# A change to a kernel

A Trainium2 kernel in Tile for eight cores. Each change is traced through the code before it is run; then its result is given, and at the end why.

## The inputs

From the reference program:

~~~python
D_MODEL = 2048
BATCH = 1
SEQ = 256
DEPTH = 1
CHUNK = 64
Q_BLOCK = 128
ROPE_THETA = 10000.0
EPS = 1e-6
DA_HEADS = 8
DA_HEAD_DIM = 128
DA_V_DIM = 2 * DA_HEAD_DIM
DA_QK_WIDTH = DA_HEADS * 2 * DA_HEAD_DIM
DA_WIDTH = DA_HEADS * DA_V_DIM
RW_HEAD_DIM = 64
RW_HEADS = D_MODEL // RW_HEAD_DIM
RW_WIDTH = RW_HEADS * RW_HEAD_DIM
RW_DECAY_RANK = max(32, int(round(math.sqrt(D_MODEL) * 1.8 / 32)) * 32)
RW_AAA_RANK = max(32, int(round(math.sqrt(D_MODEL) * 1.8 / 32)) * 32)
RW_GATE_RANK = max(32, int(round(0.6 * D_MODEL ** 0.8 / 32)) * 32)
RW_GN_EPS = 1e-5 * RW_HEAD_DIM
RW_TOTAL = 3 * RW_WIDTH + RW_DECAY_RANK + RW_AAA_RANK + RW_GATE_RANK
D_FF = -(-8 * D_MODEL // (3 * 256)) * 256
OFF_DA_Q = 0
OFF_DA_K = OFF_DA_Q + DA_QK_WIDTH
OFF_DA_V = OFF_DA_K + DA_QK_WIDTH
OFF_RW = OFF_DA_V + DA_WIDTH
OFF_GATE = OFF_RW + RW_TOTAL
N_IN = OFF_GATE + 2 * D_MODEL
kernel_name = "hybrid_diffattn_rwkv7_gated_block"
~~~

The reference program's inputs, by name, type and shape, before any split over the cores:

~~~text
x: bfloat16 [1, 256, 2048]
w_in: bfloat16 [1, 2048, 16832]
b_gate: bfloat16 [1, 4096]
g_mix_pre: bfloat16 [1, 2048]
g_mix_post: bfloat16 [1, 2048]
g_ffn_pre: bfloat16 [1, 2048]
g_ffn_post: bfloat16 [1, 2048]
da_lambda_q: bfloat16 [1, 2, 128]
da_lambda_k: bfloat16 [1, 2, 128]
da_subln_g: bfloat16 [1, 256]
rw_mu: bfloat16 [1, 6592]
rw_w0: bfloat16 [1, 2048]
rw_w_up: bfloat16 [1, 96, 2048]
rw_a0: bfloat16 [1, 2048]
rw_a_up: bfloat16 [1, 96, 2048]
rw_g_up: bfloat16 [1, 256, 2048]
rw_k_k: bfloat16 [1, 2048]
rw_k_a: bfloat16 [1, 2048]
rw_r_k: bfloat16 [1, 32, 64]
rw_ln_w: bfloat16 [1, 2048]
rw_ln_b: bfloat16 [1, 2048]
w_branch_a: bfloat16 [1, 2048, 2048]
w_branch_b: bfloat16 [1, 2048, 2048]
w_out: bfloat16 [1, 2048, 2048]
w_ffn_in: bfloat16 [1, 2048, 11264]
w_ffn_out: bfloat16 [1, 5632, 2048]
~~~

## The kernel

This version passes the check below. Parts that the changes do not touch are left out, as marked.

~~~python
import math
import numpy as np
import ml_dtypes
import concourse.bass as bass
from concourse import mybir
from contextlib import ExitStack
ACT = mybir.ActivationFunctionType
ALU = mybir.AluOpType
AX = mybir.AxisListType
BF = mybir.dt.bfloat16
F32 = mybir.dt.float32
ALL8 = ("core_a", "core_b", "hbm")
def input_shard_spec():
    c3 = (None, None, ALL8)
    c2 = (None, ALL8)
    return {
        "w_branch_a": c3, "w_branch_b": c3, "w_out": (None, ALL8, None), "w_ffn_out": c3,
        "rw_w_up": c3, "rw_a_up": c3, "rw_g_up": c3,
        "rw_w0": c2, "rw_a0": c2, "rw_k_k": c2, "rw_k_a": c2,
        "rw_r_k": (None, ALL8, None), "rw_ln_w": c2, "rw_ln_b": c2,
        "g_ffn_post": c2,
    }
# ... lines 23 to 47 left out
    data = np.concatenate([a.astype(np.float32) for _, a in parts], 1).astype(ml_dtypes.bfloat16)
    return data, offs
def kernel(tc, ins, outs):
    nc = tc.nc
    V, S, G, PE, SY = nc.vector, nc.scalar, nc.gpsimd, nc.tensor, nc.sync
    out = outs[0]
    mm = PE.matmul
    P = 128
    with tc.sbuf_pool(name="cst", bufs=1) as cp, \
# ... lines 57 to 61 left out
        def acc_tile(name):
            return pacc.tile([P, 2, 256], F32, name=name, tag="acc")
        def rw_tile(name, shape=(P, 512), dt=F32):
            return prw.tile(list(shape), dt, name=name, tag="rw")
        def at_tile(name, shape=(P, 512), dt=F32):
            return pat.tile(list(shape), dt, name=name, tag="at")
# ... lines 68 to 72 left out
        xt = p1.tile([P, 2, 2048], BF, name="xt", tag="big")
        LOW = ap.tile([P, 8, 256], BF, name="LOW", tag="LOW")
        cont = ap.tile([P, 4096], BF, name="cont", tag="cont")
# ... lines 76 to 79 left out
        OA = ap.tile([P, 2, 8, 256], BF, name="OA", tag="OA")
        NW = 8
        def wtile(name):
            return wp.tile([P, 16, 256], BF, name=name, tag="w", bufs=NW)
        data, offs = _consts()
        cst_d = nc.inline_tensor(data, name="cst_tab")
        cst = cp.tile([P, data.shape[1]], BF, name="cst")
        def C(n):
            o, w = offs[n]
            return cst[:, o:o + w]
        pra = p1.tile([16, 128], BF, name="pra")
        prm = p1.tile([P, 128], BF, name="prm")
        prm2 = p1.tile([36, 128], BF, name="prm2")
        pT2 = cp.tile([P, 36], F32, name="pT2")
        onesb = cp.tile([P, 128], BF, name="onesb")
# ... lines 95 to 105 left out
        W = ins["w_in"][0].rearrange("(k p) c -> p k c", p=P)
        wlow = ap.tile([P, 16, 128], BF, name="wlow", tag="wl")
        for i in range(2):
            SY.dma_start(out=wlow[:, i * 8:i * 8 + 8, :], in_=W[:, i * 8:i * 8 + 8, bass.ds(pid * 56 + 12288, 128)])
        def load_w_dyn(name, off, pieces=2):
            t = wtile(name)
            n = 16 // pieces
            for i in range(pieces):
                SY.dma_start(out=t[:, i * n:(i + 1) * n, :],
                             in_=W[:, i * n:(i + 1) * n, bass.ds(pid * 256 + off, 256)])
            return t
        def vrow(r, apv, n):
            G.dma_start(out=prm[r:r + n, :], in_=apv.rearrange("(r c) -> r c", c=128))
# ... lines 119 to 142 left out
        onesf = cp.tile([P, 128], F32, name="onesf")
        V.memset(onesf[:], 1.0)
        kcon = cp.tile([P, 4], F32, name="kcon")
# ... lines 146 to 149 left out
        mhalf = cp.tile([P, 16], F32, name="mhalf")
# ... lines 151 to 153 left out
        if True:
            sem_i = [0]
            def bcast(dst, src, pattern, acquire):
                s = cc.sems[sem_i[0]]
                sem_i[0] += 1
                inc = cc.remote_dma_broadcast_einops(dst, src, remote_sem=s, repeat=pattern)
                cc.wait_inc(s, inc, acquire=[acquire])
            man = ExitStack()
            man.enter_context(tc.manual_schedule(engines={mybir.EngineType.PE, mybir.EngineType.Activation, mybir.EngineType.DVE}))
            xg = p1.tile([P, 16, 256], BF, name="xg", tag="xg")
            gmT = cp.tile([P, 16], F32, name="gmT")
            S.preload_act_table_set("natural_log_exp_and_others")
            warm = at_tile("warm")
            def spin(n):
                for _ in range(n):
                    mm(warm[:, 0:128], onesb[:], onesb[:], start=True, stop=True)
            spin(22)
            pT = cp.tile([P, 128], F32, name="pT")
            def pv(j):
                return pT[:, j:j + 1]
            ss = cp.tile([P, 2], F32, name="ss")
            ss4 = cp.tile([P, 2, 4], F32, name="ss4")
            rstd = cp.tile([P, 2], F32, name="rstd")
            tsrc = {}
            KB = (0, 1, 2, 3)
            KO = [kb * 4 + i for kb in KB for i in range(4)]
# ... lines 180 to 182 left out
            for i, kb in enumerate(KB):
# ... lines 184 to 189 left out
                for t in range(2):
                    junk = p1.tile([P, 1024], BF, name="junk", tag="junk")
                    S.activation(junk[:, 0:512], xt[:, t, kb * 512:(kb + 1) * 512], ACT.Square, accum_out=ss4[:, t, i:i + 1])
            for i, k in enumerate(KO):
                if i < 15:
                    V.tensor_scalar(xg[:, k, :], tsrc[k], gmT[:, k:k + 1], None, ALU.mult)
                else:
                    S.activation(xg[:, k, :], tsrc[k], ACT.Copy, scale=gmT[:, k:k + 1])
            V.tensor_reduce(ss[:], ss4[:], AX.X, ALU.add)
            S.activation(rstd[:], ss[:], ACT.Ln, scale=1.0 / 2048, bias=kcon[:, 1:2])
            S.activation(rstd[:], rstd[:], ACT.Exp, scale=-0.5)
            S.preload_act_table_set("exp_and_others")
            spin(10)
            dg = cp.tile([P, 2, 128], F32, name="dg", tag="dg")
            def proj(ps, w, c0, lo=0, hi=16):
                for i in range(lo, hi):
                    k = KO[i]
                    mm(ps, w[:, k, c0:c0 + 128], xg[:, k, :], start=i == 0, stop=i == 15)
            lps = at_tile("lps", (P, 256))
            proj(lps[:], wlow, 0, 0, 8)
            spin(6)
            proj(lps[:], wlow, 0, 8, 16)
            for t in range(2):
                V.tensor_scalar(dg[:, t, :], eye, rstd[:, t:t + 1], None, ALU.mult)
# ... lines 214 to 216 left out
            dp = cp.tile([P, 32], F32, name="dp")
            V.tensor_scalar(dp[:, 0:6], pT[:, 48:54], -1.0, 1.0, ALU.mult, ALU.add)
            V.tensor_scalar(dp[:, 6:7], pT[:, 72:73], -1.0, 1.0, ALU.mult, ALU.add)
            rps = at_tile("rps", (P, 256))
            mm(rps[:], onesf[:], dg[:].rearrange("p a b -> p (a b)"), start=True, stop=True)
            rbc = cp.tile([P, 256], F32, name="rbc")
            V.tensor_copy(rbc[:], rps[:])
            def dv(j):
                return dp[:, j:j + 1]
            def shift_mix(dst, ps, mu, om, n=P, pm=None):
                pb = tp.tile([P, 258], BF, name="pb", bufs=3)
                pm = pm or tp.tile([P, 256], BF, name="pm", bufs=3)
                G.memset(pb[:, 1:2], 0.0)
                V.tensor_tensor(pb[:, 2:258], ps, rbc[:], ALU.mult)
                V.tensor_scalar(pm[:], pb[:, 1:257], mu, None, ALU.mult)
                V.scalar_tensor_tensor(dst, pb[0:n, 2:258], om[0:n], pm[0:n, :], ALU.mult, ALU.add)
            lowx = ap.tile([64, 256], BF, name="lowx")
            shift_mix(lowx[:], lps[:], pv(72), dv(6), 64, cp.tile([P, 256], BF, name="pml", tag="gpost"))
            bcast(LOW[0:64], lowx[:], "R p f -> S p R f", LOW[:])
            gpost = cp.tile([P, 256], BF, name="gpost", tag="gpost")
            SY.dma_start(out=gpost[:], in_=ins["g_ffn_post"][0:1].broadcast_to([P, 256]))
            wr = load_w_dyn("wr", 6144)
            wv = load_w_dyn("wv", 10240)
            SY.dma_start(out=cst[:, 768:], in_=cst_d[:, 768:])
            lam_t = p1a.tile([P, 4, 128], BF, name="lam_t")
            SY.dma_start(out=lam_t[:, 0:2, :], in_=ins["da_lambda_q"][0:1].broadcast_to([P, 2, 128]))
            SY.dma_start(out=lam_t[:, 2:4, :], in_=ins["da_lambda_k"][0:1].broadcast_to([P, 2, 128]))
            SY.dma_start(out=gup[24:56, 0, :], in_=gu[0:32, :])
            SY.dma_start(out=gup[0:56, 1:5, :], in_=gu[32:256, :].rearrange("(s p) c -> p s c", p=56))
            wq = load_w_dyn("wq", 0)
            wkk = load_w_dyn("wkk", 2048)
            xow = ap.tile([32, 2048], BF, name="xow", tag="wl")
# ... lines 249 to 253 left out
            def load_w_st(name, src):
                t = wtile(name)
                sv = src.rearrange("(k p) c -> p k c", p=P)
                for i in range(2):
                    SY.dma_start(out=t[:, i * 8:(i + 1) * 8, :], in_=sv[:, i * 8:(i + 1) * 8, :])
                return t
            wba = load_w_st("wba", ins["w_branch_a"][0])
            wbb = load_w_st("wbb", ins["w_branch_b"][0])
            wo_t = wtile("wo")
            wo = wo_t[:].rearrange("p a b -> p (a b)").rearrange("p (k c) -> p k c", k=2)
            wov = ins["w_out"][0].rearrange("(k p) c -> p k c", p=P)
            for i in range(2):
                SY.dma_start(out=wo[:, :, i * 1024:(i + 1) * 1024], in_=wov[:, :, i * 1024:(i + 1) * 1024])
            FI = ins["w_ffn_in"][0].rearrange("(k p) c -> p k c", p=P)
# ... lines 268 to 278 left out
            V.tensor_scalar(dp[:, 12:14], pT[:, 60:62], 0.5, None, ALU.mult)
            V.tensor_scalar(dp[:, 14:16], pT[:, 60:62], -0.5, 1.0, ALU.mult, ALU.add)
            V.tensor_scalar(dp[:, 20:22], pT[:, 75:77], 0.8, None, ALU.mult)
            rx = p1.tile([P, 2, 256], BF, name="rx")
            kx = p1.tile([P, 2, 256], BF, name="kx")
            vx = p1.tile([P, 2, 256], BF, name="vx")
            thl = p1a.tile([P, 2, 256], BF, name="thl")
            kk = p1a.tile([P, 512], BF, name="kk", tag="kk")
            sq = p1.tile([P, 512], BF, name="sq", tag="sq")
# ... lines 288 to 296 left out
            thw = p1a.tile([P, 512], F32, name="thw", tag="thw")
            tha = p1a.tile([P, 512], BF, name="tha", tag="tha")
# ... lines 299 to 318 left out
            nn = p1.tile([P, 512], F32, name="nn", tag="nn")
# ... lines 320 to 323 left out
            L = p1a.tile([P, 512], F32, name="L", tag="L")
# ... lines 325 to 327 left out
            rn = p1a.tile([P, 512], BF, name="rn", tag="rn")
            Gp = p1.tile([P, 512], BF, name="Gp", tag="Gp")
            Gm = p1.tile([P, 512], BF, name="Gm")
            Gx = p1.tile([P, 512], BF, name="Gx", tag="Gx")
            GC = cp.tile([P, 8], F32, name="GC")
# ... lines 333 to 338 left out
            pr = p1.tile([P, 1024], BF, name="pr", tag="junk")[:, 0:516].rearrange("p (a b) -> p a b", a=2)
            def evac_r(f, a):
                G.memset(pr[:, f, 1:2], 0.0)
                V.tensor_tensor(pr[:, f, 2:258], a[:, 0, :], rbc[:], ALU.mult)
            Kz = p1.tile([P, 2, 512], BF, name="Kz")
            Bz = p1.tile([P, 2, 512], BF, name="Bz")
            G.memset(Bz[:], 0.0)
            G.memset(Kz[:], 0.0)
            an = p1a.tile([P, 512], BF, name="an")
            G.tensor_scalar(an[:], tha[:], -0.5, -0.5, ALU.mult, ALU.add)
            ak = p1a.tile([P, 512], BF, name="ak")
# ... lines 350 to 357 left out
            AR = p1.tile([P, 4, 2, 128], BF, name="AR")
            def v4(t):
                return t[:].rearrange("p (a b) -> p a b", b=128)
# ... lines 361 to 365 left out
            for p in range(2):
                sl = slice(64 * p, 64 * p + 64)
                kz_ = V.tensor_tensor(Kz[sl, p, :], kp[sl, :], Gm[sl, :], ALU.mult)
            mask_us = C("ups").unsqueeze(1).broadcast_to([P, 4, 128])
            mask_ui = C("upi").unsqueeze(1).broadcast_to([P, 4, 128])
            mask_lo = C("lo").unsqueeze(1).broadcast_to([P, 4, 128])
            mask_bd = C("bd").unsqueeze(1).broadcast_to([P, 2, 128])
            ABK = p1.tile([P, 8, 4, 128], BF, name="ABK", tag="big")
            ABs, AKs, ABr, AKr = ([ABK[:, 2 * j + T] for T in range(2)] for j in range(4))
            Wc = p1.tile([P, 2, 4, 64], BF, name="Wc", tag="Gp")
            Uu = p1.tile([P, 2, 4, 64], BF, name="Uu", tag="Gx")
            Vz = p1.tile([P, 2, 2, 2, 128], BF, name="Vz")
            G.memset(Vz[:], 0.0)
            Khz = p1.tile([P, 2, 2, 2, 128], BF, name="Khz")
            Bhz = p1.tile([P, 2, 2, 2, 128], BF, name="Bhz")
            G.memset(Khz[:], 0.0)
            G.memset(Bhz[:], 0.0)
            Vu = p1.tile([P, 2, 2, 128], BF, name="Vu")
            Z01 = [tp.tile([P, 4, 128], BF, name=f"Z{T}") for T in range(2)]
            scale = 128 ** -0.5
            cr = p1.tile([P, 256], BF, name="cr")
            sr = p1.tile([P, 256], BF, name="sr")
            vt = p1.tile([P, 2, 256], BF, name="vt")
            ros = [p1.tile([P, 2, 256], BF, name=f"ro{i}") for i in range(2)]
            qr, kr = ros
            gate = [ap.tile([P, 2, 256], BF, name=f"gate{i}") for i in range(2)]
            late = []
            def gate_act():
                while late:
                    dst, gp = late.pop(0)
                    S.activation(gp[:], gp[:], ACT.Exp, scale=-1.0)
                    S.activation(gp[:], gp[:], ACT.Ln, bias=onesf[:, 0:1])
                    S.activation(dst, gp[:], ACT.Exp, scale=-1.0)
            def fillgen():
                for i, w in enumerate((wq, wkk)):
                    a = acc_tile(f"qk{i}")
                    for f in range(2):
                        for k in range(16):
                            mm(a[:, f, :], w[:, k, f * 128:(f + 1) * 128], xg[:, k, :], start=k == 0, stop=k == 15)
                            if k < 15 or f == 0:
                                yield
                    if i == 0:
                        with tc.issue_after((kz_).ins):
                            V.tensor_tensor(cr[:], C("cos"), rbc[:], ALU.mult)
                            V.tensor_tensor(sr[:], C("sin"), rbc[:], ALU.mult)
                    ro = ros[i]
                    rb = tp.tile([P, 2, 256], BF, name="rb", bufs=1)
                    qb = tp.tile([P, 2, 256], BF, name="qb", bufs=1)
# ... lines 414 to 416 left out
                    V.tensor_tensor(rb[64:128], qb[0:64], sr[0:64].unsqueeze(1).broadcast_to([64, 2, 256]), ALU.mult)
                    V.tensor_tensor(ro[:], ro[:], rb[:], ALU.add)
                    yield
                for t in range(2):
                    a = acc_tile(f"vv{t}")
                    for k in range(16):
                        mm(a[:, 0, :], xg[:, k, t * 128:(t + 1) * 128], wvv[:, k, :], start=k == 0, stop=k == 15)
# ... lines 424 to 427 left out
                for i, w in enumerate((wga, wgb)):
                    for f in range(2):
                        a = acc_tile(f"g{i}{f}")
                        for k in range(16):
                            mm(a[:, 0, :], w[:, k, f * 128:(f + 1) * 128], xg[:, k, :], start=k == 0, stop=k == 15)
                            if k < 15:
                                yield
                        gp = p1a.tile([P, 256], F32, name=f"gp{i}{f}", tag="tha" if f == 0 else "rn") if i == 0 else p1.tile([P, 256], F32, name=f"gp{i}{f}")
                        V.tensor_tensor(gp[:], a[:, 0, :], rbc[:], ALU.mult)
                        V.tensor_scalar(gp[:], gp[:], pT2[:, 32 + 2 * i + f:33 + 2 * i + f], -40.0, ALU.add, ALU.max)
                        late.append((gate[i][:, f, :], gp))
                        yield
            fg = fillgen()
            def fill(n):
                for _ in range(n):
                    if next(fg, 0) == 0:
                        break
            def amat(dst, Xz, T, part, mask):
                ps = rw_tile("amps", (P, 4, 128))
                for f in range(2):
                    for p in range(2):
                        o = f * 256 + T * 128
                        mm(ps[:, f * 2 + p, :], Xz[:, p, o:o + 128], AR[:, f * 2 + T, part, :], start=True, stop=True)
                V.tensor_tensor(dst, ps[:], mask, ALU.mult)
            def chunk_solve(T):
                amat(ABs[T], Bz, T, 0, mask_us)
# ... lines 454 to 458 left out
                XX = tp.tile([P, 4, 128], BF, name=f"XX{T}")
# ... lines 460 to 463 left out
                Z = Z01[T]
                yield
                XT = ABs[T]
                def av():
                    ps = rw_tile("avps", (P, 4, 64))
                    for f in range(2):
                        for p in range(2):
                            mm(ps[:, f * 2 + p, :], AKs[T][:, f * 2 + p, :], Vu[:, T, f, p * 64:p * 64 + 64], start=True, stop=True)
                    S.copy(Z[:, :, 64:128], ps[:])
# ... lines 473 to 475 left out
                def sqx(X, XT, lev):
                    nxt = nx = None
                    if lev < 5:
# ... lines 479 to 481 left out
                        nxt = tp.tile([P, 4, 128], BF, name=f"XT{T}")
                        S.copy(nxt[:], xtp[:])
                        if lev < 4:
# ... lines 485 to 487 left out
                            nx = tp.tile([P, 4, 128], BF, name=f"XX{T}")
                            S.copy(nx[:], xp[:])
                    return nxt, nx
                def addz(XT, Z, lev):
                    zps = rw_tile("zps", (P, 4, 128))
                    for h in range(4):
                        mm(zps[:, h, :], XT[:, h, :], Z[:, h, :], start=True, stop=True)
                    if lev < 5:
                        zn = tp.tile([P, 4, 128], BF, name=f"Z{T}")
                        V.tensor_tensor(zn[:], zps[:], Z[:], ALU.add)
                        return zn
                    V.tensor_tensor(Wc[:, T], zps[:, :, 0:64], Z[:, :, 0:64], ALU.add)
                    V.tensor_tensor(Uu[:, T], zps[:, :, 64:128], Z[:, :, 64:128], ALU.add)
                lev0 = 0
                if T == 0:
# ... lines 503 to 506 left out
                    vmix()
                    fill(6)
                    av()
                    fill(6)
                    Z = addz(XT, Z, 0)
                    yield
                    Z = addz(XT1, Z, 1)
                    yield
                    XT, XX = XT2, XX2_
                    lev0 = 2
                for lev in range(lev0, 6):
                    nxt, nx = sqx(XX, XT, lev)
                    Z = addz(XT, Z, lev)
                    XT, XX = nxt, nx
                    yield
            def rparts(T):
                for dst, Xz in ((AKr[T], Kz), (ABr[T], Bz)):
                    amat(dst, Xz, T, 1, mask_ui)
            xoT = cp.tile([P, 2, 16, 16], BF, name="xoT")
            xog = cp.tile([P, 2, 16, 16], BF, name="xog", tag="rbx")
            gpp = cp.tile([P, 16], F32, name="gpp")
            ll = cp.tile([P, 2, 128], F32, name="ll", tag="dg")
            l2 = cp.tile([P, 2], F32, name="l2")
            lam = cp.tile([P, 1], F32, name="lam")
            oaT = ap.tile([P, 2, 2, 128], BF, name="oaT")
            def lam_own():
                xops = at_tile("xops", (P, 16, 32), BF)
                for k in range(16):
                    PE.transpose(xops[:, k, :], xow[:, k * 128:(k + 1) * 128], eye[0:32, 0:32])
                S.copy(xoT[:].rearrange("p t f b -> p f t b"), xops[:].rearrange("p f (t b) -> p f t b", t=2))
                p2s = at_tile("p2s", (P, 36))
                mm(p2s[:], prm2[:], eye[0:36, 0:36], start=True, stop=True)
                V.tensor_copy(pT2[:], p2s[:])
                lo_ = ExitStack()
                lo_.enter_context(tc.issue_after((kz_).ins))
                V.tensor_tensor(gpp[:], pT2[:, 0:16], pT2[:, 16:32], ALU.mult)
                for T in range(2):
                    V.tensor_tensor(xog[:, T], xoT[:, T], pT2[:, 16:32].unsqueeze(2).broadcast_to([P, 16, 16]), ALU.mult)
                V.tensor_tensor(ll[:], lam_t[:, 0:2, :], lam_t[:, 2:4, :], ALU.mult)
                V.tensor_reduce(l2[:], ll[:], AX.X, ALU.add)
                lo_.close()
                S.activation(l2[:], l2[:], ACT.Exp)
                V.tensor_tensor(lam[:], l2[:, 1:2], l2[:, 0:1], ALU.subtract)
                V.tensor_scalar(lam[:], lam[:], -0.2, None, ALU.add)
            def softmax(t):
                nk = 128 * (t + 1)
                sps = at_tile("sps", (P, 2, 256))
                for c in range(2):
                    mm(sps[:, c, 0:nk], qr[:, c, t * 128:(t + 1) * 128], kr[:, c, 0:nk], start=True, stop=False)
                    mm(sps[:, c, 0:nk], C("mL"), C("mR")[:, 256 - nk:256], start=False, stop=True)
                nb = tp.tile([P, 2], F32, name="nb")
                V.tensor_reduce(nb[:], sps[:, :, 0:nk], AX.X, ALU.max, negate=True)
                V.tensor_scalar(nb[:], nb[:], scale, None, ALU.mult)
                pe = tp.tile([P, 2, 256], F32, name="pe", bufs=1)
                sm = tp.tile([P, 2], F32, name="sm")
                yield
                for c in range(2):
                    S.activation(pe[:, c, 0:nk], sps[:, c, 0:nk], ACT.Exp, scale=scale, bias=nb[:, c:c + 1], accum_out=sm[:, c:c + 1])
                V.reciprocal(sm[:], sm[:])
                V.tensor_tensor(sm[:, 1:2], sm[:, 1:2], lam[:], ALU.mult)
                pd = tp.tile([P, 256], BF, name="pd")
                V.tensor_scalar(pe[:, 0, 0:nk], pe[:, 0, 0:nk], sm[:, 0:1], None, ALU.mult)
                V.scalar_tensor_tensor(pd[:, 0:nk], pe[:, 1, 0:nk], sm[:, 1:2], pe[:, 0, 0:nk], ALU.mult, ALU.add)
                yield
                tps = at_tile("ptps", (P, 2, 128), BF)
                pdT = tp.tile([P, 2, 128], BF, name="pdT")
                for b in range(t + 1):
                    PE.transpose(tps[:, b, :], pd[:, b * 128:(b + 1) * 128], eye)
                S.copy(pdT[:, 0:t + 1, :], tps[:, 0:t + 1, :])
                yield
                ops_ = at_tile("ops", (P, 256))
                for b in range(t + 1):
                    mm(ops_[:], pdT[:, b, :], vt[:, b, :], start=b == 0, stop=b == t)
                so = tp.tile([P, 1], F32, name="so")
                rs = tp.tile([P, 1], F32, name="rs")
                oj = tp.tile([P, 256], BF, name="oj", bufs=1)
                S.activation(oj[:], ops_[:], ACT.Square, accum_out=so[:])
                S.activation(rs[:], so[:], ACT.Ln, scale=1.0 / 256, bias=kcon[:, 0:1])
                S.activation(rs[:], rs[:], ACT.Exp, scale=-0.5)
                on = tp.tile([P, 256], BF, name="on", bufs=1)
                V.tensor_scalar(on[:], ops_[:], rs[:], None, ALU.mult)
                yield
                otp = at_tile("otp", (P, 2, 128), BF)
                for f in range(2):
                    PE.transpose(otp[:, f, :], on[:, f * 128:(f + 1) * 128], eye)
                for f in range(2):
                    S.activation(oaT[:, t, f, :], otp[:, f, :], ACT.Copy, scale=dv(20 + f))
                bcast(OA[:, t], oaT[:, t].rearrange("p a b -> p (a b)"), "R p f -> S p R f", OA[:, t])
                yield
            Gh = p1.tile([P, 512], BF, name="Gh")
            Kh = p1.tile([P, 512], BF, name="Kh", tag="Kh")
            Bh = p1.tile([P, 512], BF, name="Bh", tag="Bh")
            gT = p1.tile([P, 512], BF, name="gT")
            rkr = p1.tile([P, 512], BF, name="rkr")
            DG = p1.tile([P, 3, 2, 128], BF, name="DG")
            Gmm = p1.tile([P, 3, 2, 128], BF, name="Gmm")
            M1 = p1.tile([P, 3, 2, 128], BF, name="M1")
            def hats():
                V.tensor_tensor(Gh[:].rearrange("p (c t) -> p c t", t=64), Gm[:].rearrange("p (c t) -> p c t", t=64),
                                GC[:].unsqueeze(2).broadcast_to([P, 8, 64]), ALU.mult)
                V.tensor_tensor(Bh[:], kb_[:], Gh[:], ALU.mult)
                V.tensor_tensor(Kh[:], kp[:], Gh[:], ALU.mult)
            def hatz(src, dst):
                tps = rw_tile("tps", (P, 4, 128), BF)
                for T in range(2):
                    for f in range(2):
                        o = f * 256 + T * 128
                        PE.transpose(tps[:, T * 2 + f, :], src[:, o:o + 128], eye)
                for q in range(2):
                    sl = slice(64 * q, 64 * q + 64)
                    S.copy(dst[sl, q].rearrange("p a b c -> p (a b) c"), tps[sl])
            def lowgate():
                zg = at_tile("zg", (P, 2, 256))
                for f in range(2):
                    for s in range(5):
                        mm(zg[:, f, :], gup[:, s, f * 128:(f + 1) * 128], sgl[:, s, :], start=s == 0, stop=s == 4)
                S.copy(gT[:], zg[:].rearrange("p a b -> p (a b)"))
            def bonus():
                bv = p1a.tile([P, 512], BF, name="bv", tag="kk")
                bps = at_tile("bps")
                mm(bps[:], C("bd"), rkr[:], start=True, stop=True)
                V.tensor_tensor(bv[:], bps[:], vx[:].rearrange("p a b -> p (a b)"), ALU.mult)
                for f in range(2):
                    sl = slice(f * 256, f * 256 + 256)
                    V.scalar_tensor_tensor(bv[:, sl], bv[:, sl], pv(66 + f), gT[:, sl], ALU.add, ALU.mult)
                for f in range(2):
                    sl = slice(f * 256, f * 256 + 256)
                    V.tensor_scalar(gT[:, sl], gT[:, sl], pv(64 + f), None, ALU.mult)
                return bv
            ARv = AR[:].rearrange("p (f t) a b -> p t f a b", f=2)
            ST = [None, Gmm[:, 0]]
            def chunk_state(c):
                T, q = c // 2, c % 2
                ps = rw_tile("gps", (P, 2, 128))
                for f in range(2):
                    mm(ps[:, f, :], Khz[:, q, T, f, :], Vu[:, T, f, :], start=True, stop=False)
                    mm(ps[:, f, :], Bhz[:, q, T, f, :], Uu[:, T, 2 * f:2 * f + 2, :].rearrange("p a b -> p (a b)"), start=False, stop=True)
                V.tensor_tensor(Gmm[:, c], ps[:], mask_bd, ALU.mult)
                if c:
                    ps = rw_tile("mps", (P, 2, 128))
                    for f in range(2):
                        mm(ps[:, f, :], Wc[:, T, 2 * f:2 * f + 2, :].rearrange("p a b -> p (a b)"), Bhz[:, q, T, f, :], start=True, stop=False)
                        mm(ps[:, f, :], eye, DG[:, c, f, :], start=False, stop=True)
                    V.tensor_tensor(M1[:, c], ps[:], mask_bd, ALU.mult)
            def chain(c):
                ps = rw_tile("sps", (P, 2, 128))
                for f in range(2):
                    mm(ps[:, f, :], eye, Gmm[:, c, f, :], start=True, stop=False)
                    mm(ps[:, f, :], M1[:, c, f, :], ST[c][:, f, :], start=False, stop=True)
                sn = p1.tile([P, 2, 128], BF, name=f"S{c + 1}")
                V.tensor_copy(sn[:], ps[:])
                ST.append(sn[:])
            def pad(T):
                for dz, du in ((Wz2, Wc), (Uz2, Uu)):
                    dzf = dz[:, T].rearrange("p (f c) i -> p f (c i)", f=2)
                    duf = du[:, T].rearrange("p (f c) i -> p f c i", f=2)
                    S.copy(dzf[:, :, 0:64], duf[:, :, 0, :])
                    S.copy(dzf[:, :, 192:256], duf[:, :, 1, :])
            def rhat(T):
                ps = rw_tile("rhps", (P, 2, 128))
                for f in range(2):
                    for p in range(2):
                        mm(ps[:, f, :], Wz2[:, T, 2 * f + p, :], ABr[T][:, 2 * f + p, :], start=p == 0, stop=p == 1)
                V.tensor_tensor(Rh[:, T], ps[:], ARv[:, T, :, 1, :], ALU.add)
            vlt = p1.tile([P, 2, 2, 128], F32, name="vlt", tag="nn")
            ysqt = p1.tile([P, 2, 2, 128], BF, name="ysqt", tag="sq")
            def y_out(T):
                ysq = ysqt[:, T]
                yt = acc_tile(f"yt{T}")
                yv = yt[:, 0, :].rearrange("p (f t) -> p f t", f=2)
                for f in range(2):
                    yps = yv[:, f, :]
                    for p in range(2):
                        mm(yps, Vz[:, T, f, p, :], AKr[T][:, 2 * f + p, :], start=p == 0, stop=False)
                    mm(yps, Uz2[:, T, 2 * f, :], ABr[T][:, 2 * f, :], start=False, stop=False)
                    for q in range(2):
                        c = 2 * T + q
                        if c:
                            mm(yps[:, q * 64:q * 64 + 64], ST[c][:, f, :], Rh[:, T, f, q * 64:q * 64 + 64],
                               start=False, stop=False, skip_group_check=True)
                    mm(yps, Uz2[:, T, 2 * f + 1, :], ABr[T][:, 2 * f + 1, :], start=False, stop=True)
                S.activation(ysq, yv, ACT.Square)
                yield
                vps = at_tile("varps", (P, 2, 128))
                mm(vps[:], C("bd"), ysq, start=True, stop=True)
                vl = vlt[:, T]
                S.activation(vl, vps[:], ACT.Ln, scale=1.0 / 64, bias=kcon[:, 3:4])
                rg = p1.tile([P, 2, 128], BF, name=f"rg{T}")
                S.activation(rg[:], vl, ACT.Exp, scale=-0.5)
                V.tensor_tensor(rg[:], rg[:], glv[:, T], ALU.mult)
                ob = ap.tile([P, 2, 128], BF, name=f"ob{T}")
                V.tensor_tensor(ob[:], yv, rg[:], ALU.mult)
                V.tensor_tensor(ob[:], ob[:], prv[:, T], ALU.add)
                bcast(OB[:, T], ob[:].rearrange("p a b -> p (a b)"), "R p f -> S p R f", OB[:, T])
                yield
            mA = ap.tile([P, 2, 2, 128], BF, name="mA")
            m2 = ap.tile([P, 2, 2, 128], BF, name="m2")
            def branch_a(T, f):
                ts = slice(T * 128, T * 128 + 128)
                a = rw_tile(f"bra{T}{f}", (P, 2, 256))
                for k in range(16):
                    mm(a[:, 0, 0:128], wba[:, k, f * 128:f * 128 + 128], OA[:, T, k // 2, (k % 2) * 128:(k % 2) * 128 + 128], start=k == 0, stop=k == 15)
                V.tensor_tensor(mA[:, T, f, :], gate[0][:, f, ts], a[:, 0, 0:128], ALU.mult)
            def branch_b(T, only=None):
                ts = slice(T * 128, T * 128 + 128)
                for f in (range(2) if only is None else (only,)):
                    a = rw_tile(f"brb{T}{f}", (P, 2, 256))
                    for k in range(16):
                        mm(a[:, 0, 0:128], wbb[:, k, f * 128:f * 128 + 128], OB[:, T, k // 2, (k % 2) * 128:(k % 2) * 128 + 128], start=k == 0, stop=k == 15)
                    mB = tp.tile([P, 128], F32, name="mB", bufs=1)
                    V.tensor_tensor(mB[:], gate[1][:, f, ts], a[:, 0, 0:128], ALU.mult)
                    V.tensor_tensor(m2[:, T, f, :], mA[:, T, f, :], mB[:], ALU.add)
# ... lines 719 to 737 left out
            def rs16(st, name, T):
                ln = cp.tile([P, 16], F32, name=name + "l", tag="rsl")
                r_ = cp.tile([P, 16], F32, name=name)
                S.activation(ln[:], st[:], ACT.Ln, scale=1.0 / 2048, bias=kcon[:, 1:2])
                S.activation(r_[:], ln[:], ACT.Exp, scale=-0.5)
                return r_
            x1s = [None, None]
            def norm(T):
# ... lines 746 to 757 left out
                x1 = ap.tile([P, 16, 16], BF, name=f"x1{T}")
                r1x = r1[:].unsqueeze(1).broadcast_to([P, 16, 16])
                V.tensor_tensor(hg, sq2, r1x, ALU.mult)
                V.tensor_tensor(hg, hg, xog[:, T], ALU.add)
                bcast(H2[:, T], hg.rearrange("p a b -> p (a b)"), "R p f -> S p R f", H2[:, T])
                V.tensor_tensor(mg, mg, r1x, ALU.mult)
                V.tensor_tensor(x1[:], mg, xoT[:, T], ALU.add)
                S.activation(sq2, x1[:], ACT.Square)
                x1s[T] = x1
# ... lines 767 to 773 left out
            def vmix():
                for T in range(2):
                    S.copy(Z01[T][:, :, 0:64], tps[:, 2 * T:2 * T + 2, :].rearrange("p a (b c) -> p (a b) c", b=2))
                vps = at_tile("vps", (P, 4, 128))
                for T in range(2):
                    for f in range(2):
                        mm(vps[:, T * 2 + f, :], vx[:, f, T * 128:(T + 1) * 128], C("cen"), start=True, stop=True)
                S.copy(Vu[:].rearrange("p a b c -> p (a b) c"), vps[:])
            tps = rw_tile("tps", (P, 4, 128), BF)
            for T in range(2):
                for f in range(2):
                    PE.transpose(tps[:, T * 2 + f, :], AR[:, f * 2 + T, 0, :], eye)
            g0, g1 = chunk_solve(0), chunk_solve(1)
            next(g0)
            next(g0)
            a20 = acc_tile("a20")
            proj(a20[:, 0, :], wv, 0, 0, 14)
            next(g0)
            proj(a20[:, 0, :], wv, 0, 14, 16)
            shift_mix(vx[:, 0, :], a20[:, 0, :], pv(52), dv(4))
            evac_r(0, a00)
            evac_r(1, a01)
            a21 = acc_tile("a21")
            proj(a21[:, 0, :], wv, 128, 0, 8)
            next(g0)
            proj(a21[:, 0, :], wv, 128, 8, 16)
            shift_mix(vx[:, 1, :], a21[:, 0, :], pv(53), dv(5))
            man.close()
            man.enter_context(tc.manual_schedule(engines={mybir.EngineType.PE, mybir.EngineType.Activation}))
            Vzf = Vz[:].rearrange("p a b c d -> p (a b) (c d)")
            Vuf = Vu[:].rearrange("p a b c -> p (a b) c")
            fill(6)
            next(g0)
            G.tensor_copy(Vzf[:, :, 0:64], Vuf[:, :, 0:64])
            G.tensor_copy(Vzf[:, :, 192:256], Vuf[:, :, 64:128])
            Uz2 = p1a.tile([P, 2, 4, 128], BF, name="Uz2", tag="L")
            Wz2 = p1a.tile([P, 2, 4, 128], BF, name="Wz2", tag="thw")
            G.memset(Uz2[:], 0.0)
            G.memset(Wz2[:], 0.0)
            for c in (1, 2):
                for f in range(2):
                    G.tensor_scalar(DG[:, c, f, :], eye, GC[:, f * 4 + c:f * 4 + c + 1], None, ALU.mult)
            fill(6)
            next(g0)
            with tc.issue_after((kz_).ins):
                for f in range(2):
                    pm = tp.tile([P, 256], BF, name="pm", bufs=3)
                    V.tensor_scalar(pm[:], pr[:, f, 1:257], pv(48 + f), None, ALU.mult)
                    V.scalar_tensor_tensor(rx[:, f, :], pr[:, f, 2:258], dv(f), pm[:], ALU.mult, ALU.add)
                V.tensor_scalar(sgl[:], sgl[:], 0.5, 0.5, ALU.mult, ALU.add)
                hats()
                V.tensor_tensor(AR[:, :, 1, :], rx[:].rearrange("p f (t b) -> p (f t) b", b=128), v4(Gp), ALU.mult)
            fill(6)
            next(g0)
            lowgate()
            next(g0)
            lam_own()
            next(g1)
            fill(4)
            next(g0)
            fill(8)
            rparts(0)
            fill(4)
            next(g0)
            next(g1)
            hatz(Kh, Khz)
            hatz(Bh, Bhz)
            Rh = p1.tile([P, 2, 2, 128], BF, name="Rh", tag="Kh")
            colA.close()
            OB = ap.tile([P, 2, 8, 256], BF, name="OB", tag="cont")
            H2 = ap.tile([P, 2, 8, 256], BF, name="H2")
            R2 = ap.tile([P, 2, 8, 16], F32, name="R2")
            RX = [ap.tile([P, 8, 256], BF, name="RX0", tag="LOW"), ap.tile([P, 8, 256], BF, name="RX1", tag="wl")]
            x1d = [nc.dram_tensor(f"x1_all{T}", [128, 2048], BF) for T in range(2)]
            colO = ExitStack()
            cc = colO.enter_context(tc.collective(replica_groups=[list(range(8))], shared_outs=[
                OA[:], OB[:], RX[0][:], RX[1][:], H2[:], R2[:]], sems=10))
            sem_i[0] = 0
            pad(0)
            s0, s1 = softmax(0), softmax(1)
            fill(8)
            next(g1)
            rhat(0)
            chunk_state(0)
            for f in range(2):
                V.scalar_tensor_tensor(rkr[:, f * 256:(f + 1) * 256], rx[:, f, :], pv(62 + f), kp[:, f * 256:(f + 1) * 256], ALU.mult, ALU.mult)
            bv = bonus()
            glv = gT[:].rearrange("p (f t b) -> p t f b", f=2, b=128)
            prv = bv[:].rearrange("p (f t b) -> p t f b", f=2, b=128)
            y0, y1 = y_out(0), y_out(1)
            fill(6)
            next(y0)
            next(g1)
            fill(4)
            next(y0)
            next(s0)
            fill(4)
            next(s0)
            next(g1)
            fill(8)
            chunk_state(1)
            next(s0)
            fill(8)
            next(g1)
            next(s1)
            next(s0)
            fill(10)
            chain(1)
            next(s1)
            next(s0)
            fill(10)
            next(g1)
            rparts(1)
            fill(8)
            next(s1)
            gate_act()
            fill(10)
            next(s1)
            next(g1)
            pad(1)
            fill(10)
            gate_act()
            next(s1)
            fill(8)
            rhat(1)
            chunk_state(2)
            fill(100)
            gate_act()
            chain(2)
            branch_a(0, 0)
# ... lines 904 to 907 left out
            SRC0 = p1.tile([P, 16, 256], BF, name="SRC0", tag="xg")
            def nbuf(T):
                if T == 0:
                    return [SRC0[:, 8 + i, :].rearrange("p (a b) -> p a b", a=16) for i in range(4)]
                return [p2.tile([P, 16, 16], BF, name=f"nb{i}")[:] for i in range(4)]
            mix(0, SRC0[:, 0:8, :].rearrange("p s (f t) -> p s f t", t=16))
# ... lines 914 to 917 left out
            ph1.close()
            p2 = ph2.enter_context(tc.sbuf_pool(name="ph2", bufs=1, reuse_waits="tile"))
            tp = ph2.enter_context(tc.sbuf_pool(name="tp2", bufs=2, reuse_waits="tile"))
            SRC1 = p2.tile([P, 8, 16, 16], BF, name="SRC1")
            F1 = [p2.tile([P, 8, 4, 128], BF, name=f"F1{T}") for T in range(2)]
            F2 = [p2.tile([P, 8, 128], BF, name=f"F2{T}") for T in range(2)]
            F3 = [p2.tile([P, 9, 128], BF, name=f"F3{T}") for T in range(2)]
            Y = [p2.tile([P, 8, 258], BF, name=f"Y{t}") for t in range(2)]
# ... lines 926 to 933 left out
            w5 = p2.tile([P, 16, 2, 64], BF, name="w5")
            FO = ins["w_ffn_out"][0].rearrange("(r c) n -> r c n", c=704)
# ... lines 936 to 948 left out
            X1 = p2.tile([P, 2, 2048], BF, name="X1")
            def x1_out(T):
                x1t = p2.tile([16, 2048], BF, name=f"x1t{T}")
                for h in range(2):
                    xps = at_tile(f"x1ps{T}{h}", (16, 8, 128), BF)
                    for f in range(8):
                        PE.transpose(xps[:, f, :], x1s[T][:, h * 8 + f, :], eye)
                    V.tensor_copy(x1t[:, h * 1024:(h + 1) * 1024], xps[:].rearrange("p a b -> p (a b)"))
                bcast(x1d[T][:, :], x1t[:], "R p f -> S (R p) f", x1d[T][:, :])
                SY.dma_start(out=X1[:, T, :], in_=x1d[T][:, :])
            def dstage():
                colO.close()
                c_ = ph2.enter_context(tc.collective(replica_groups=[list(range(8))], shared_outs=shared, sems=10))
                sem_i[0] = 0
                return c_
            def glu(dst, gps, ups, r2g, r2u, n, shape):
                g = tp.tile([P, 256], F32, name="gg")
                sg = tp.tile([P, 256], BF, name="gs")
                u = tp.tile([P, 256], BF, name="uu")
                def v(t):
                    w = t[0:n, 0:shape * 128]
                    return w if shape == 1 else w.rearrange("p (a b) -> p a b", b=128)
                V.tensor_tensor(v(g), gps, r2g, ALU.mult)
                ls = S.activation(v(sg), v(g), ACT.Silu)
                V.tensor_tensor(v(u), ups, r2u, ALU.mult)
                V.tensor_tensor(dst, v(sg), v(u), ALU.mult)
                return ls
            def lg(i, gu_, k):
                if i < 4:
                    return wfi[i // 2][gu_][:, k, (i % 2) * 128:(i % 2) * 128 + 128]
                return w45[gu_][:, k, 64:192]
            def v16(ps):
                return ps.rearrange("p (a b) -> p a b", b=16)
            fo = [[p2.tile([P, 4, 128], BF, name=f"fo0{T}"), p2.tile([P, 128], BF, name=f"fo1{T}"), p2.tile([64, 128], BF, name=f"fo2{T}")] for T in range(2)]
            h2s = [H2[:, T].rearrange("p r (f t) -> p r f t", t=16) for T in range(2)]
            r2s = [R2[:, T].rearrange("p a b -> p (a b)") for T in range(2)]
            def ff_in(T, b):
                h2 = h2s[T]
                r2x = r2s[T].unsqueeze(1).broadcast_to([P, 2, 128])
                a = rw_tile(f"ff{T}{b}", (P, 2, 256))
                av = a[:].rearrange("p j (i t) -> p j i t", t=128)
                for i in range(2):
                    for j in range(2):
                        for k in range(16):
                            mm(v16(av[:, j, i, :]), lg(2 * b + i, j, k), h2[:, :, k, :], start=k == 0, stop=k == 15)
                    yield
                glu(fo[T][0][:, 2 * b:2 * b + 2, :], av[:, 0], av[:, 1], r2x, r2x, P, 2)
                yield
            def ff_z(T):
                h2, r2 = h2s[T], r2s[T]
                a = rw_tile(f"ffz{T}", (P, 2, 256))
                for j in range(2):
                    for k in range(16):
                        mm(v16(a[:, j, 0:128]), lg(4, j, k), h2[:, :, k, :], start=k == 0, stop=k == 15)
                for k in range(16):
                    mm(v16(a[:, 0, 128:256]), w5[:, k].rearrange("p a b -> p (a b)"), h2[:, :, k, :], start=k == 0, stop=k == 15)
                glu(fo[T][1][:], a[:, 0, 0:128], a[:, 1, 0:128], r2, r2, P, 1)
                return glu(fo[T][2][:], a[0:64, 0, 128:256], a[64:128, 0, 128:256], r2[0:64], r2[64:128], 64, 1)
            def f_ag1(T):
                bcast(F1[T][:].rearrange("p r t f -> p r (t f)"), fo[T][0][:].rearrange("p t f -> p (t f)"), "R p f -> S p R f", F1[T][:])
            def f_ag2(T):
                bcast(F2[T][:], fo[T][1][:], "R p f -> S p R f", F2[T][:])
                sm_ = cc.sems[sem_i[0]]
                sem_i[0] += 1
                inc = cc.remote_dma_broadcast_einops(F3[T][0:64, 1:9, :], fo[T][2][:], remote_sem=sm_, repeat="R p f -> S p R f")
                inc += cc.remote_dma_broadcast_einops(F3[T][64:128, 0:8, :], fo[T][2][:], remote_sem=sm_, repeat="R p f -> S p R f")
                cc.wait_inc(sm_, inc, acquire=[F3[T][:]])
# ... lines 1016 to 1020 left out
            def run(T, b, mid=None, late=None):
                g = ff_in(T, b)
                next(g)
                if mid:
                    next(mid)
                next(g)
                if late:
                    next(late)
                next(g)
# ... lines 1030 to 1058 left out
            def ffn_out(t):
# ... lines 1060 to 1072 left out
                yg = p2.tile([P, 258], BF, name=f"yg{t}")
                yj = tp.tile([P, 256], BF, name="yj")
                ysum = tp.tile([P, 1], F32, name="ysum")
# ... lines 1076 to 1080 left out
            def final(t):
                sst = tp.tile([P, 1], F32, name="sst")
                V.tensor_reduce(sst[:], Y[t][:, :, 256:258], AX.XY, ALU.add)
                rr_ = tp.tile([P, 1], F32, name="rr_")
                S.activation(rr_[:], sst[:], ACT.Ln, scale=1.0 / 2048, bias=kcon[:, 1:2])
                S.activation(rr_[:], rr_[:], ACT.Exp, scale=-0.5)
                ot = p2.tile([P, 8, 256], BF, name=f"ot{t}")
# ... lines 1088 to 1103 left out
~~~

## The check

Each version is built for the chip and then run in the instruction-level simulator with its race detector on. The run must end, and the outputs must be finite and agree with the reference within bounds. A version can fail by a data race, a semaphore race, a deadlock, NaN or inf, wrong values, a read of memory that it has not written, or a refusal by the build. The simulator fills memory that was never written with NaN and refuses most reads of bytes that still belong to an earlier tile. Tile gives a tile its slot at its first write; tiles of one tag take their slots in the order in which the code first writes them, while other ready work may be reordered; a deadlock over slots is found when the kernel is built. The race detector takes semaphore waits and drains, with what follows from them, as order. Queue order serves between TensorE's matmuls and transposes, except in the row-tile case below; on another engine it does not order a compute instruction's write after an earlier compute instruction's read, whatever the distance. It also counts as data races, when nothing orders them, two engines on one PSUM bank and 32-partition quadrant, reads included; two matmuls from different row tiles of one tiling mode into one bank and quadrant; and two Pool instructions in which different Q7 cores both read or both write the same 16 partitions, the cores being counted from each operand's start partition. A wait on an engine's compute instruction covers its earlier compute instructions. Most reads of SBUF or PSUM bytes last written under another tensor's name are refused, padding included.

## Change 1, to the kernel above

~~~diff
--- before.py
+++ after.py
@@ -229,7 +229,7 @@
                 G.memset(pb[:, 1:2], 0.0)
                 V.tensor_tensor(pb[:, 2:258], ps, rbc[:], ALU.mult)
                 V.tensor_scalar(pm[:], pb[:, 1:257], mu, None, ALU.mult)
-                V.scalar_tensor_tensor(dst, pb[0:n, 2:258], om[0:n], pm[0:n, :], ALU.mult, ALU.add)
+                return V.scalar_tensor_tensor(dst, pb[0:n, 2:258], om[0:n], pm[0:n, :], ALU.mult, ALU.add)
             lowx = ap.tile([64, 256], BF, name="lowx")
             shift_mix(lowx[:], lps[:], pv(72), dv(6), 64, cp.tile([P, 256], BF, name="pml", tag="gpost"))
             bcast(LOW[0:64], lowx[:], "R p f -> S p R f", LOW[:])
@@ -405,7 +405,7 @@
                             if k < 15 or f == 0:
                                 yield
                     if i == 0:
-                        with tc.issue_after((kz_).ins):
+                        with tc.issue_after((vx_).ins):
                             V.tensor_tensor(cr[:], C("cos"), rbc[:], ALU.mult)
                             V.tensor_tensor(sr[:], C("sin"), rbc[:], ALU.mult)
                     ro = ros[i]
@@ -538,7 +538,7 @@
                 mm(p2s[:], prm2[:], eye[0:36, 0:36], start=True, stop=True)
                 V.tensor_copy(pT2[:], p2s[:])
                 lo_ = ExitStack()
-                lo_.enter_context(tc.issue_after((kz_).ins))
+                lo_.enter_context(tc.issue_after((vx_).ins))
                 V.tensor_tensor(gpp[:], pT2[:, 0:16], pT2[:, 16:32], ALU.mult)
                 for T in range(2):
                     V.tensor_tensor(xog[:, T], xoT[:, T], pT2[:, 16:32].unsqueeze(2).broadcast_to([P, 16, 16]), ALU.mult)
@@ -779,6 +779,8 @@
                     for f in range(2):
                         mm(vps[:, T * 2 + f, :], vx[:, f, T * 128:(T + 1) * 128], C("cen"), start=True, stop=True)
                 S.copy(Vu[:].rearrange("p a b c -> p (a b) c"), vps[:])
+            a20 = acc_tile("a20")
+            proj(a20[:, 0, :], wv, 0, 0, 8)
             tps = rw_tile("tps", (P, 4, 128), BF)
             for T in range(2):
                 for f in range(2):
@@ -786,8 +788,7 @@
             g0, g1 = chunk_solve(0), chunk_solve(1)
             next(g0)
             next(g0)
-            a20 = acc_tile("a20")
-            proj(a20[:, 0, :], wv, 0, 0, 14)
+            proj(a20[:, 0, :], wv, 0, 8, 14)
             next(g0)
             proj(a20[:, 0, :], wv, 0, 14, 16)
             shift_mix(vx[:, 0, :], a20[:, 0, :], pv(52), dv(4))
@@ -797,12 +798,12 @@
             proj(a21[:, 0, :], wv, 128, 0, 8)
             next(g0)
             proj(a21[:, 0, :], wv, 128, 8, 16)
-            shift_mix(vx[:, 1, :], a21[:, 0, :], pv(53), dv(5))
+            vx_ = shift_mix(vx[:, 1, :], a21[:, 0, :], pv(53), dv(5))
             man.close()
             man.enter_context(tc.manual_schedule(engines={mybir.EngineType.PE, mybir.EngineType.Activation}))
             Vzf = Vz[:].rearrange("p a b c d -> p (a b) (c d)")
             Vuf = Vu[:].rearrange("p a b c -> p (a b) c")
-            fill(6)
+            fill(12)
             next(g0)
             G.tensor_copy(Vzf[:, :, 0:64], Vuf[:, :, 0:64])
             G.tensor_copy(Vzf[:, :, 192:256], Vuf[:, :, 64:128])
@@ -815,7 +816,7 @@
                     G.tensor_scalar(DG[:, c, f, :], eye, GC[:, f * 4 + c:f * 4 + c + 1], None, ALU.mult)
             fill(6)
             next(g0)
-            with tc.issue_after((kz_).ins):
+            with tc.issue_after((vx_).ins):
                 for f in range(2):
                     pm = tp.tile([P, 256], BF, name="pm", bufs=3)
                     V.tensor_scalar(pm[:], pr[:, f, 1:257], pv(48 + f), None, ALU.mult)
@@ -823,21 +824,20 @@
                 V.tensor_scalar(sgl[:], sgl[:], 0.5, 0.5, ALU.mult, ALU.add)
                 hats()
                 V.tensor_tensor(AR[:, :, 1, :], rx[:].rearrange("p f (t b) -> p (f t) b", b=128), v4(Gp), ALU.mult)
+            next(g1)
+            next(g0)
             fill(6)
             next(g0)
+            next(g1)
             lowgate()
             next(g0)
-            lam_own()
+            rparts(0)
             next(g1)
-            fill(4)
+            fill(6)
             next(g0)
-            fill(8)
-            rparts(0)
-            fill(4)
-            next(g0)
-            next(g1)
             hatz(Kh, Khz)
             hatz(Bh, Bhz)
+            lam_own()
             Rh = p1.tile([P, 2, 2, 128], BF, name="Rh", tag="Kh")
             colA.close()
             OB = ap.tile([P, 2, 8, 256], BF, name="OB", tag="cont")
@@ -861,39 +861,36 @@
             glv = gT[:].rearrange("p (f t b) -> p t f b", f=2, b=128)
             prv = bv[:].rearrange("p (f t b) -> p t f b", f=2, b=128)
             y0, y1 = y_out(0), y_out(1)
-            fill(6)
+            fill(8)
             next(y0)
             next(g1)
-            fill(4)
+            fill(8)
             next(y0)
+            fill(6)
+            next(g1)
             next(s0)
-            fill(4)
+            fill(8)
+            chunk_state(1)
             next(s0)
             next(g1)
             fill(8)
-            chunk_state(1)
             next(s0)
-            fill(8)
-            next(g1)
             next(s1)
-            next(s0)
             fill(10)
             chain(1)
             next(s1)
             next(s0)
+            next(g1)
             fill(10)
-            next(g1)
             rparts(1)
-            fill(8)
+            next(s1)
+            next(s0)
+            fill(10)
+            next(s1)
+            pad(1)
+            fill(10)
             next(s1)
             gate_act()
-            fill(10)
-            next(s1)
-            next(g1)
-            pad(1)
-            fill(10)
-            gate_act()
-            next(s1)
             fill(8)
             rhat(1)
             chunk_state(2)
~~~

### Trace

1. Hunks in order.
 - `shift_mix` now returns its last `V.scalar_tensor_tensor`.
 - `fillgen`: the cr/sr products go behind `vx_` instead of `kz_`.
 - `lam_own`: the same swap for gpp, xog, ll, l2.
 - `a20` (tag "acc") and `proj(..., 0, 8)` move ahead of the hoisted `tps`; the 0..14 segment becomes 0..8 and 8..14.
 - `vx_` is bound to the second vx mix; `fill(6)` becomes `fill(12)`.
 - The rx/hats/AR block goes behind `vx_`.
 - `next(g1)` starts earlier, `rparts(0)` moves up, and `lam_own()` moves below both `hatz` calls; several fills go.
 - The y0/s0/s1/g1 tail is reordered, and one `gate_act()` goes.

2. Is `vx_` bound before each use? `fillgen` reaches `tc.issue_after((vx_).ins)` only when its i=0 part ends, and no `fill` runs before vmix. vmix reads both halves of `vx`, and the passing order already runs four `next(g0)` before the second half is written. The diff keeps four before `vx_`, so vmix and its two `fill(6)` run in the fifth. `lam_own` and the rx block come later still. `kz_` also came from a V call used with `.ins`, so the object is of the same kind. The other callers ignore the return value.

3. Does an edge behind `vx_` form a cycle? It goes from an earlier DVE instruction to later ones, and `vx_` needs a21, wv, rbc, pb and pm. None of these comes from cr, sr, xog, ll, hats or AR part 1. `AR[:, :, 0, :]`, which g0 needs, lies outside the block. No cycle.

4. a20 accumulation: segments i=0..7, 8..13, 14..15 with `start=i == 0` and `stop=i == 15`. There is one start and one stop over sixteen k values. An acc tile is 2*256*4 = 2048 bytes, one bank, so the interleaved rw matmuls cannot clear its bits.

5. Can a20 starve for an acc slot? a00 and a01 are read by `evac_r` after a20 is complete, before and after the diff alike. But these two are `at` tiles, so they hold no slot of the acc tag, which has two. The printed g0 lines allocate only rw tiles, so the order within the acc tag does not change. The slot for a20 comes free by earlier vector reads in the manual order, and these cannot depend on matmuls that follow a20. Part of the code before this is left out (lines 767 to 773), but nothing printed there holds a slot.

6. g0 trips. The calls are four, then one after `fill(12)`, one after the next `fill(6)`, then after `next(g1)`, after `fill(6)`, after `lowgate`, and after the last `fill(6)`: ten in total. The old list is also ten. From vmix on, the printed yields are addz 0, addz 1 and levels 2 to 5: six, so calls 5 to 10 finish at level 5. Wc[:,0] and Uu[:,0] stand before `pad(0)`.

7. g1 trips. Old: after lam_own, before hatz, before rhat(0), after y0, after s0, after chunk_state(1), before rparts(1), before pad(1): eight. New: three before hatz, one before rhat(0), one after the first y0, one after the second y0, one after the second s0, one after chain(1) and s0: eight. `pad(1)`, `rhat(1)` and `chunk_state(2)` follow the eighth. The yields of chunk_solve are partly left out, yet the equal count removes both an early StopIteration and a missing level 5. g1's first trip follows vmix, so Vu and Z01[1] are written.

8. Does the earlier `rparts(0)` read written data? It multiplies by `AR[:, f * 2 + T, part, :]` with part 1. The rx block writes `AR[:, :, 1, :]` in full above it. Kz and Bz are older. `lowgate` reads sgl after its tensor_scalar in the same block, and `hatz` reads Kh and Bh after `hats()`.

9. Does the later `lam_own` leave pT2 unwritten for a reader? The printed reader is the gate bias, `pT2[:, 32 + 2 * i + f:...]`. One pass of q or k is 16+15 yields plus one, 32; two make 64. With 16 per vv tile (tail partly left out) the gates start after 96, the first bias at 112. Fills before the new lam_own: 12 + 12 in vmix + 6 + 6 + 6 = 42. Even without any vv yields the first bias would be at 80. pT2 is written first.

10. lam_own's other ties. xow (tag "wl") must be released before RX1 takes the slot; the transposes still stand ahead of `colA.close()` and RX1. `lam` is first read in the second step of s0, later. xops is 16*32*2 = 1024 bytes and p2s 144 bytes, each read at once by S.copy or V.tensor_copy, so they hold no at slot. The l2 Exp waits on vector work that needs no later ACT instruction.

11. Are qr, kr and vt ready? After lam_own the fills are 8 (50), 8 (58), y0, 8 (66), y0, 6 (72), and then s0 starts. 72 passes the 64 that kr needs; the old order met 64 exactly. Next: 80, s0 second; 88, s0 third and s1 first; 98, s1 second and s0 fourth, which reads vt[:,0] emitted by 80; 108, s1 third and s0 fifth; 118, s1 fourth, which reads vt[:,1] emitted by 96; 128, s1 fifth. Each generator gets five trips, matching its five yields.

12. A new overlap: y0 opens yt0 at 58 and its last reader comes at 66, so vv0 (first matmul at 65) now opens before `V.tensor_tensor(ob[:], yv, ...)` is written. Does vv0 wait for yt0, whose reader waits for the varps matmul behind vv0? That would need yt0's slot to be the only one. The tag has two slots, and qk1's reads are emitted by the 64th trip, so vv0 finds a slot without yt0. The question closes on qk1's slot.

13. At tiles: sps is held only between a generator's first and second trip. Between s0's trips lies chunk_state(1), between s1's chain(1) and fills, none on the at tag. Single-buffer SBUF: `on` of s0 is read in s0 fifth, ahead of s1 fourth; pe and oj are finished within their step.

14. Broadcasts keep the order y0, s0, s1, so sem_i hands out the same semaphores. chain(1) follows chunk_state(1), and ST[1] is Gmm[:, 0] from chunk_state(0).

15. The removed `gate_act`: `late` is a list drained by `while late`. At 128 it holds two gates, in separate gp tiles (tags tha and rn). The rest drain after `fill(100)`, which exhausts the generator, before `branch_a(0, 0)`. No gate is lost. The Trainium skill's ScalarE page says a load is put before each activation that needs a set, so the different Ln/Exp sequence changes time and not values.

16. Weighing: no printed line loses a producer, a slot or a trip count. The riskiest new access is vv0 taking an acc bank while yt0 is open; it closes on the slot that qk1's reads free. The remaining doubt is in the left-out parts of chunk_solve and fillgen. The forecast is a pass.

Verdict before the run: it passes the check (chance of passing: 87 in 100).

### Result

The version passed the check.

## Why change 1 passed

A near version read memory that it had not written, or went out of bounds:

~~~text
concourse.bass_interp.WorkerFailure: Worker process crashed during simulation: 1 (exit code 1), 2 (exit code 1), 3 (exit code 1), 4 (exit code 1), 5 (exit code 1), 6 (exit code 1), 7 (exit code 1), 8 (exit code 1)
Worker 1 raised RuntimeError: Attempt to read data for sbuf tensor ro1_566 (id: 96) accessed memory that's uninitialized
(The other workers' errors are in this exception's `raised`, and on stderr.)
~~~

From that version to this one:

~~~diff
--- before.py
+++ after.py
@@ -827,5 +827,5 @@
             next(g1)
             next(g0)
-            fill(4)
+            fill(6)
             next(g0)
             next(g1)
@@ -834,5 +834,5 @@
             rparts(0)
             next(g1)
-            fill(4)
+            fill(6)
             next(g0)
             hatz(Kh, Khz)
@@ -852,5 +852,5 @@
             pad(0)
             s0, s1 = softmax(0), softmax(1)
-            fill(6)
+            fill(8)
             next(g1)
             rhat(0)
@@ -862,8 +862,8 @@
             prv = bv[:].rearrange("p (f t b) -> p t f b", f=2, b=128)
             y0, y1 = y_out(0), y_out(1)
-            fill(6)
+            fill(8)
             next(y0)
             next(g1)
-            fill(6)
+            fill(8)
             next(y0)
             fill(6)
@@ -881,4 +881,5 @@
             next(s1)
             next(s0)
+            next(g1)
             fill(10)
             rparts(1)
~~~

`fillgen` writes `kr`, which is `ros[1]` and is named `ro1`, late in its q/k section. Each of `wq` and `wkk` takes 16 + 15 yields plus the final one, 32, so the last write, `V.tensor_tensor(ro[:], ro[:], rb[:], ALU.add)`, is emitted in trip 64. `softmax(0)` reads `kr[:, c, 0:nk]` in the first `next(s0)`.

By the code, a read placed ahead of the write in program order has no producer to depend on. By the message, the simulator refuses such a read.

Here the trips before that call are 12, then 6 + 6 in `vmix`, then 6, 6, 6, 8, 8, 8 and 6: 72. `ro1` is finished eight trips early. The kernel before the change had 6 + 12 + 6 + 6 + 4 + 8 + 4 + 8 + 6 + 4 = 64, exactly enough.

The near version has 4, 4, 6, 6, 6 where this one has 6, 6, 8, 8, 8, so ten fewer: 62. Trips 63 and 64 were still to come, so `ro1` had not been written when the score matmul was emitted. The other line that differs, `next(g1)` ahead of `fill(10)`, stands after that read and changes the trips of g1, not those of `fillgen`. The message names `ro1_566` but not the reader; the first score matmul of `softmax(0)` is the likely one.

On a chip. No chip run of this version is shown, and a pass in the simulator leaves that open.

The trace in hindsight. Step 11 decided it: 72 trips before the first `next(s0)` against the 64 that `kr` needs, and 64 in the old order. Both recount correctly, and the near version's 62 confirms the threshold.

Step 2 is false where it says "no `fill` runs before vmix": `fill(12)` runs before the fifth `next(g0)`, in which step 2 itself places vmix. The binding is still safe because `vx_` is assigned ahead of that `fill(12)`.

Step 5 is too wide where it says that the printed g0 lines allocate only rw tiles: g0 also calls `vmix()`, which takes the at tile `vps`. The order within the acc tag is untouched by it.

Steps 5 and 12 rest on the unprinted creation of the acc pool, and step 5 also on that of `a00` and `a01`. Steps 6 and 7 rest on unprinted parts of `chunk_solve`, and the vt trips in step 11 on unprinted vv lines. The pass shows for this version that none of them hides a slot deadlock or a read of unwritten data.

To carry over. When a change moves consumers among calls that step a filler generator, count the generator's trips before each consumer's first read and compare with the trip that emits the write.
